# A change to a kernel

A Trainium2 kernel in raw Bass. Each change is traced through the code before it is run; then its result is given, and at the end why.

## The inputs

From the reference program:

~~~python
D_MODEL = 1024
BATCH = 1
SEQ = 256
DEPTH = 2
N_META = 16
N_EVEN = (DEPTH + 1) // 2
N_ODD = DEPTH // 2
EPS = 1e-6
CONV_CH = D_MODEL // 2
CONV_WIDTH = 31
SB_HEADS = 8
SB_HEAD_DIM = 64
SB_WIDTH = SB_HEADS * SB_HEAD_DIM
Q_BLOCK = 128
EVEN_IN = 2 * CONV_CH + 3 * SB_WIDTH
EVEN_MIX = CONV_CH + SB_WIDTH
LRU_WIDTH = 1408
LRU_BLOCKS = 16
LRU_BLOCK_DIM = LRU_WIDTH // LRU_BLOCKS
LRU_CONV_WIDTH = 4
LRU_C = 8.0
D_FF = 2688
N_EXPERTS = 8
TOP_K = 2
D_FF_EXPERT = 3584
kernel_name = 'hybrid_conv_stickbreak_rglru_moe'
_drawn_inputs = setup_inputs
def setup_inputs(seed: int = 0) -> dict:
    key = jax.random.key(seed)
    ks = list(jax.random.split(key, 40))
    D = D_MODEL
    PE, PO = N_EVEN, N_ODD
    def nrm(k, shape, scale):
        return scale * jax.random.normal(k, shape, jnp.float32)
    def gain(k, shape):
        return 1.0 + 0.05 * jax.random.normal(k, shape, jnp.float32)
    u = jax.random.uniform(ks[26], (PO, LRU_WIDTH), jnp.float32, 0.9, 0.999)
    p = u ** (1.0 / LRU_C)
    lru_lambda = jnp.log(p) - jnp.log1p(-p)
    return {
        'x': nrm(ks[0], (BATCH, SEQ, D), 1.0),
        'meta_tokens': nrm(ks[1], (N_META, D), 1.0),
        'mix_norm_even': gain(ks[2], (PE, D)),
        'w_in_even': nrm(ks[3], (PE, D, EVEN_IN), D ** -0.5),
        'conv_w': nrm(ks[4], (PE, CONV_WIDTH, CONV_CH), CONV_WIDTH ** -0.5),
        'conv_b': nrm(ks[5], (PE, CONV_CH), 0.01),
        'conv_ln_g': gain(ks[6], (PE, CONV_CH)),
        'conv_ln_b': nrm(ks[7], (PE, CONV_CH), 0.01),
        'q_norm_g': gain(ks[8], (PE, SB_HEAD_DIM)),
        'k_norm_g': gain(ks[9], (PE, SB_HEAD_DIM)),
        'w_out_even': nrm(ks[10], (PE, EVEN_MIX, D), EVEN_MIX ** -0.5),
        'ffn_norm_even': gain(ks[11], (PE, D)),
        'ffn_w_gate': nrm(ks[12], (PE, D, D_FF), D ** -0.5),
        'ffn_w_up': nrm(ks[13], (PE, D, D_FF), D ** -0.5),
        'ffn_w_down': nrm(ks[14], (PE, D_FF, D), D_FF ** -0.5),
        'mix_norm_odd': gain(ks[15], (PO, D)),
        'w_in_odd': nrm(ks[16], (PO, D, 2 * LRU_WIDTH), D ** -0.5),
        'lru_conv_w': nrm(ks[17], (PO, LRU_CONV_WIDTH, LRU_WIDTH), LRU_CONV_WIDTH ** -0.5),
        'lru_conv_b': nrm(ks[18], (PO, LRU_WIDTH), 0.01),
        'gate_r_w': nrm(ks[19], (PO, LRU_BLOCKS, LRU_BLOCK_DIM, LRU_BLOCK_DIM), LRU_BLOCK_DIM ** -0.5),
        'gate_r_b': nrm(ks[20], (PO, LRU_WIDTH), 0.01),
        'gate_i_w': nrm(ks[21], (PO, LRU_BLOCKS, LRU_BLOCK_DIM, LRU_BLOCK_DIM), LRU_BLOCK_DIM ** -0.5),
        'gate_i_b': nrm(ks[22], (PO, LRU_WIDTH), 0.01),
        'lru_lambda': lru_lambda,
        'w_out_odd': nrm(ks[23], (PO, LRU_WIDTH, D), LRU_WIDTH ** -0.5),
        'ffn_norm_odd': gain(ks[24], (PO, D)),
        'router_w': nrm(ks[25], (PO, D, N_EXPERTS), D ** -0.5),
        'moe_w_gate': nrm(ks[27], (PO, N_EXPERTS, D, D_FF_EXPERT), D ** -0.5),
        'moe_w_up': nrm(ks[28], (PO, N_EXPERTS, D, D_FF_EXPERT), D ** -0.5),
        'moe_w_down': nrm(ks[29], (PO, N_EXPERTS, D_FF_EXPERT, D), D_FF_EXPERT ** -0.5),
    }
def setup_inputs(seed=0):
    import zlib
    import numpy as np
    out = dict(_drawn_inputs(seed))
    spreads = {}
    factors = {'conv_ln_b': 3.759, 'q_norm_g': 2.806, 'gate_r_b': 31.391, 'gate_i_b': 8.0}
    for name, (base, spread) in spreads.items():
        noise = np.random.default_rng([zlib.crc32(name.encode()), seed]).standard_normal(out[name].shape)
        drawn = base * np.exp(spread * noise) if base else spread * noise
        out[name] = __import__('jax').numpy.asarray(drawn.astype(out[name].dtype))
    for name, factor in factors.items():
        out[name] = (out[name] * factor).astype(out[name].dtype)
    return out
~~~

## The kernel

This version passes the check below. Parts that the changes do not touch are left out, as marked.

~~~python
import numpy as np
import concourse.bass as bass
from concourse import mybir
from contextlib import ExitStack
F32 = mybir.dt.float32
F32R = mybir.dt.float32r
I32 = mybir.dt.int32
ALU = mybir.AluOpType
ACT = mybir.ActivationFunctionType
AX = mybir.AxisListType
D = 1024
SEQ = 256
META = 16
T = SEQ + META
KD = D // 128
# ... lines 16 to 28 left out
NE = 8
# ... lines 30 to 37 left out
for _name, _n in (("mix_norm_even", KD), ("ffn_norm_even", KD), ("mix_norm_odd", KD), ("conv_w", CONV_W * CT),
                  ("conv_b", CT), ("ln_g", CT), ("ln_b", CT), ("q_g", 1), ("k_g", 1), ("lru_conv_w", LRU_CONV * KL),
                  ("lru_conv_b", KL), ("r_b", KL), ("i_b", KL), ("lam", KL), ("router", KD * NE)):
# ... lines 41 to 44 left out
QC = 32
GROUPS = 128 // QC
# ... lines 47 to 49 left out
QCOUNT = tuple(T - q for q in QSTART)
QOFF = (0, QCOUNT[0], QCOUNT[0] + QCOUNT[1])
NS = sum(QCOUNT)
HIDE = 1e9
CON = {}
# ... lines 55 to 61 stand in the diff
RANK_OF_ITEM = (0, 4, 1, 5, 2, 6, 3, 7)
LARGE = 4
def shape_constants():
    c = np.zeros((128, NCON), np.float32)
    p = np.arange(128)[:, None]
    m = np.arange(128)[None, :]
    def put(name, a):
        c[:, CON[name][0]:CON[name][0] + CON[name][1]] = a
    put("ident", p == m)
    put("headblk", p // HD == m // HD)
    put("tri_ge", p >= m)
    put("tri_lt", p < m)
    put("iota", m)
# ... lines 75 to 79 left out
    put("hide", HIDE * (mask - 1))
    e = np.arange(NE)
    put("tie", (e[None, :] < e[:, None]).reshape(1, -1))
    put("erow", e[None, :])
# ... lines 84 to 89 stand in the diff
BAND_UNITS = [[m for m in (2 * j, 2 * j + 1) if m < KL] for j in range((KL + 1) // 2)]
BAND_TILES = [(m, g, i) for ms in BAND_UNITS for m in ms for g in range(2) for i in band_inputs(m)]
def unit_table():
    units = []
# ... lines 94 to 100 left out
    for c in range(CONV_PE, CT):
        units.append(("diag", c, GROUPS * SHIFTS, QC))
# ... lines 103 to 120 left out
    for k0 in range(0, KL, 2):
        units.append(("w_out_odd", k0, min(2, KL - k0), D))
# ... lines 123 to 135 left out
assert GROUPS * SHIFTS >= CONV_W > GROUPS * (SHIFTS - 1)
PAD = GROUPS * (SHIFTS - 1)
# ... lines 138 to 141 left out
PER_ITEM = 3 * sum(WIDTHS) * D // (128 * WIDTH)
# ... lines 143 to 153 left out
def n_units(s):
    return WIDTHS[s] * D // (128 * WIDTH)
# ... lines 156 to 169 left out
def trunk_kernel(nc, a, out):
    base = [(nc.sbuf_base + 63) // 64 * 64]
    ctx = ExitStack()
    def sb(name, shape, dt=F32):
        n = 4
        for s in shape[1:]:
            n *= s
        t = nc.alloc_sbuf_tensor_at(name, shape, dt, offset=base[0])
        base[0] += (n + 31) // 32 * 32
        return t
    with ctx:
# ... lines 181 to 186 left out
        ones = sb("ones", [128, 128])
        eps = sb("eps", [128, 1])
        lam_top = base[0]
        c4 = sb("c4", [128, KL])
        c8n = sb("c8n", [128, KL])
# ... lines 192 to 198 stand in the diff
        hn_hi = sb("hn_hi", [128, KD, T], F32R)
        hn_lo = sb("hn_lo", [128, KD, T], F32R)
        scr = sb("scr", [128, KD, T])
        rs = sb("rs", [128, 2, T])
# ... lines 203 to 205 left out
        base[0] = phase
        shifted = sb("shifted", [128, 2, GROUPS, PAD + T])
        tap_rows = sb("tap_rows", [128, GROUPS * SHIFTS, GROUPS * CT])
        assert base[0] <= phase + 2 * 4 * KD * T
        base[0] = phase + 2 * 4 * KD * T
# ... lines 211 to 222 left out
        base[0] = phase
# ... lines 224 to 230 left out
        base[0] = phase
# ... lines 232 to 236 left out
        gg = sb("gg", [128, KL, SEQ])
        base[0] += 4 * KL * (T - SEQ)
# ... lines 239 to 244 left out
        base[0] = hn_top + 2 * 4 * KD * T
        h_tok = sb("h_tok", [128, 2, D])
        base[0] = top + 4 * KD * T
        acc = sb("acc", [128, 2, D])
        sel_m = sb("sel_m", [128, 2, CHUNK])
        sel_t = sb("sel_t", [128, 2 * CHUNK])
        cmpa = sb("cmpa", [128, 2 * NE, NE])
        cmpb = sb("cmpb", [128, 2 * NE, NE])
        assert base[0] <= tt_end
        base[0] = tt_end
        gain = sb("gain", [128, D])
        assert base[0] <= hn_top + 2 * 4 * KD * T
        xs = sb("xs", [128, 2, D])
# ... lines 258 to 262 left out
        turn_top = base[0]
# ... lines 264 to 269 left out
        ys = sb("ys", [128, D])
        st = sb("st", [128, 16])
        lg = sb("lg", [128, 2, NE])
        rank = sb("rank", [128, 2, NE])
        chosen = sb("chosen", [128, 2, NE])
# ... lines 275 to 283 left out
        base[0] = lam_top
# ... lines 285 to 287 left out
        cap = sb("cap", [128, NE])
        pick = sb("pick", [128, MAX_EXTRA + 1, NE])
        assert base[0] <= lam_end
        base[0] = turn_top
        xnt = sb("xnt", [128, KD, SEQ])
# ... lines 293 to 298 stand in the diff
        assert base[0] <= hn_top
        base[0] = nc.sbuf_usable_end // 32 * 32 - 7 * 4 * WIDTH
        assert m_end <= base[0] and over_xb <= base[0] + 4 * WIDTH, (m_end, over_xb, base[0])
        over_xb_raw = sb("over_xb_raw", [128, WIDTH])
        over_gates_raw = [sb(f"over_gates_raw{i}", [128, WIDTH]) for i in range(6)]
# ... lines 304 to 309 left out
        P = ctx.enter_context(nc.psum_tensor("P", [128, 8, 512], F32))
        def cst(name):
            o, n = CON[name]
            return con[:, o:o + n]
        def v(name, i=0, n=1):
            o = VEC[name][0] + i
            return vec[:, o:o + n]
        def sem(name):
            return ctx.enter_context(nc.semaphore(name))
# ... lines 319 to 359 left out
            sem(n) for n in ("xb_ready", "xb_hi_ready", "xb_lo_ready", "gelu_ready", "gates_ready"))
        lam_exp, lam_ready = sem("lam_exp"), sem("lam_ready")
        conv_begun, tanh_ready, input_scaled, decay_ready, bscale_ready, xi_ready = (
            sem(n) for n in ("conv_begun", "tanh_ready", "input_scaled", "decay_ready", "bscale_ready", "xi_ready"))
# ... lines 364 to 371 stand in the diff
        selt_done, selt_ready = sem("selt_done"), sem("selt_ready")
        silu_ready, h_ready, turned, ht_hi_ready, ht_ready = (
            sem(n) for n in ("silu_ready", "h_ready", "turned", "ht_hi_ready", "ht_ready"))
        ys_ready, scattered, acc_added = (sem(n) for n in ("ys_ready", "scattered", "acc_added"))
# ... lines 376 to 411 left out
        def by_token(n, cols=slice(0, T)):
            return rs[:, 0:1, cols].to_broadcast([128, n, cols.stop - cols.start])
        def first_root(n):
            return rs0[:, :].unsqueeze(1).to_broadcast([128, n, T])
# ... lines 416 to 442 left out
        def _(sp):
            def load_taps():
                sp.wait_ge(tap_rows_set, 1)
                rows = tap_rows[:, :, :].rearrange("p (g r) x -> p g (r x)", g=GROUPS)
                for j in range(GROUPS):
                    r0 = 1 if j == GROUPS - 1 else 0
                    n = GROUPS * CT * (SHIFTS - 1 - r0) + CT
                    at = VEC["conv_w"][0] + (GROUPS - 2 - j + GROUPS * r0) * CT
                    for g in range(GROUPS):
                        sp.dma_start(rows[QC * j:QC * j + QC, g, GROUPS * CT * r0:GROUPS * CT * r0 + n],
                                     a["vec"][QC * g:QC * g + QC, at:at + n]).then_inc(tap_rows_in, 16)
            def shift_rows():
                sp.wait_ge(pad_set, 1)
                sp.wait_ge(uin_ready, 2)
                for j in range(GROUPS):
                    for g in range(GROUPS):
                        sp.dma_start(shifted[QC * j:QC * j + QC, :, g, PAD + j:PAD + T],
                                     uin[QC * g:QC * g + QC, CONV_PE:CT, 0:T - j]).then_inc(shifted_in, 16)
# ... lines 461 to 484 left out
            sp.dma_start(gain[:, :], a["gain"].to_broadcast([128, D])).then_inc(gain_in, 16)
# ... lines 486 to 489 left out
            def load_expert(i, e, first=False):
                def load(k, src, kk):
                    if first and k < 6:
                        sp.wait_ge(y_lo_ready, KL)
                    elif first and k < MOE_RAW - 1:
                        sp.wait_ge(unit_used, U_MOE + (k - 6) - RAW + 1)
                    elif first and k == MOE_RAW - 1:
# ... lines 497 to 515 left out
            sp.wait_ge(head_ready, 1)
# ... lines 517 to 520 left out
            sp.wait_ge(head_ready, 2)
# ... lines 522 to 531 left out
        def _(pool):
            pool.memset(ones[:, :], 1.0).then_inc(ones_set, 1)
            pool.memset(eps[:, :], EPS).then_inc(ones_set, 1)
            for i in range(2):
                u = U_DIAG + i
                if i == 0:
                    pool.wait_ge(con_in, 16)
                    pool.wait_ge(tap_rows_in, 16 * GROUPS * GROUPS)
# ... lines 540 to 546 left out
        def _(act):
            steps = [0]
            def step(ins):
                steps[0] += 1
                ins.then_inc(act_step, 1)
                act.wait_ge(act_step, steps[0])
            def split_hi(u):
# ... lines 554 to 557 left out
                act.activation(whi[u % HI][:, 0:w], raw[u % RAW][:, 0:w], ACT.Copy).then_inc(hi_ready, 1)
# ... lines 559 to 572 left out
            def first_high(half):
                act.wait_ge(raw_full[0] if half else first_in, 16)
                w = slice(unit_width(0) // 2 * half, unit_width(0) // 2 * (half + 1))
                act.activation(whi[0][:, w], raw[0][:, w], ACT.Copy).then_inc(hi_ready if half else first_hi, 1)
            def after(u):
# ... lines 578 to 611 left out
                elif U_FFN1 <= u < U_FFN2 and (u - U_FFN1) % 2 == 1:
# ... lines 613 to 619 left out
                    act.activation(hid_hi[:, 2 * j:2 * j + n], fh[:, 0:n], ACT.Copy).then_inc(ffn_hi, 1)
# ... lines 621 to 653 left out
                elif U_GELU <= u <= U_OUT_O:
# ... lines 655 to 657 left out
                    if u < U_OUT_O:
                        n = min(2, KL - 2 * g)
                        act.wait_ge(unit_used, u + 1)
                        act.activation(gg[:, 2 * g:2 * g + n], P[:, gelu_bank(g):gelu_bank(g) + n, 0:SEQ],
# ... lines 662 to 665 left out
            def value_rows(c):
                act.activation(vf[:, c], P[:, (4, 5, 0)[c], :], ACT.Copy, scale=rs_tok[:, c:c + 1]).then_inc(v_copied, 1)
            def attention():
# ... lines 669 to 681 left out
                def high(p):
                    act.wait_ge(pv_done, p + 1)
                    act.activation(mix_hi[:, CT + p], P[:, values_bank(p), 0:T], ACT.Copy).then_inc(attn_hi, 1)
# ... lines 685 to 706 left out
                for c in range(CT):
                    act.wait_ge(ln_silu, c + 1)
                    act.activation(mix_hi[:, c], uin[:, c], ACT.Copy).then_inc(ln_hi, 1)
# ... lines 710 to 721 left out
            def xb_high(j):
                n = min(2, KL - 2 * j)
                act.wait_ge(xb_ready, TAPS * (2 * j + n))
                act.activation(xb_hi[:, 2 * j:2 * j + n], xc[:, 2 * j:2 * j + n], ACT.Copy).then_inc(xb_hi_ready, 1)
# ... lines 726 to 729 left out
            def decay_roots():
                for ms in BAND_UNITS:
                    act.activation(tt[:, ms[0]:ms[0] + len(ms)], tt[:, ms[0]:ms[0] + len(ms)], ACT.Sqrt)\
                        .then_inc(bscale_ready, 1)
            def y_high(m):
                act.wait_ge(y_ready, m + 1)
                act.activation(xb_hi[:, m, 0:SEQ], tt[:, m, META:T], ACT.Copy).then_inc(y_hi_ready, 1)
# ... lines 737 to 768 left out
            def split_item_hi(i, k, after_small=False):
# ... lines 770 to 775 left out
                act.activation(whi[u % HI][:, :], moe_raw[k % MOE_RAW][:, :], ACT.Copy).then_inc(hi_ready, 1)
# ... lines 777 to 779 left out
                split_item_hi(0, k)
            def turned_copy(c, half):
                k = slice(4 * half, 4 * half + 4) if half is not None else slice(0, KD)
                return xnt[:, k, 128 * c:128 * c + 128], P[:, 2 * c:2 * c + 2, :].rearrange("p b (k t) -> p (b k) t", t=128)[:, k]
            def squares(c):
# ... lines 785 to 798 stand in the diff
            for c in range(2):
                act.activation(ex[:, c], lg[:, c], ACT.Exp, scale=st[:, 6 + c:7 + c], bias=st[:, 8 + c:9 + c])\
                    .then_inc(lexp_ready, 1)
            def gathered_rows(w):
                return P[:, 6:8, :].rearrange("p b (k t) -> p (b k) t", t=CHUNK)[:, :, 0:w]
            def xe_high(i):
                act.wait_ge(gathered, nth(i, 1, 1))
                act.activation(xe_hi[:, :, :], gathered_rows(CHUNK), ACT.Copy).then_inc(xe_hi_ready, 1)
            def xe_small(i):
                act.wait_ge(gathered, nth(i, 1, 1))
                act.activation(xe_f[:, :, :], gathered_rows(SMALL), ACT.Copy).then_inc(xe_ready, 1)
            for half in range(2):
                k = slice(4 * half, 4 * half + 4)
                act.wait_ge(gathered if half else gathered_half, 1)
                act.activation(xe_hi[:, k], gathered_rows(CHUNK)[:, k], ACT.Copy)\
                    .then_inc(xe_hi_ready if half else xe_hi_half, 1)
            def finish(i, was_small):
                act.wait_ge(unit_used, nth(i, PER_ITEM, U_MOE + PER_ITEM))
                if was_small:
                    act.activation(ys[:, 0:512], P[:, 4, :], ACT.Copy).then_inc(ys_ready, 1)
                else:
                    act.activation(ys[:, :].rearrange("p (b n) -> p b n", b=2), P[:, 4:6, :], ACT.Copy).then_inc(ys_ready, 1)
            def used(i, k):
                act.wait_ge(unit_used, nth(i, PER_ITEM, U_MOE + k + 1))
            def turn_high(i, s):
                act.wait_ge(turned, nth(i, STEPS, s + 1))
                act.activation(ht_hi[:, 0:WIDTHS[s]], turn_banks(s), ACT.Copy).then_inc(ht_hi_ready, 1)
            def sel_turned(i):
                act.wait_ge(selt_done, nth(i, 1, 1))
                act.activation(sel_t[:, :], P[:, 7, 0:2 * CHUNK], ACT.Copy).then_inc(selt_ready, 1)
            def small_turn_copy(i, s):
                act.wait_ge(turned, nth(i, STEPS, s + 1))
                act.activation(ht_f[:, 0:WIDTHS[s] // 2], small_turned(s), ACT.Copy).then_inc(ht_ready, 1)
            def large(i, first, after_small, whole=False):
# ... lines 833 to 835 left out
                for k in range(PER_ITEM):
                    if not (first and k < READY):
# ... lines 838 to 841 left out
                    for s in range(STEPS):
                        if done == u_unit(s) - 1:
                            used(i, done)
                            if not (first and s == 0):
# ... lines 846 to 875 left out
            act.wait_ge(head_ready, 2)
# ... lines 877 to 882 left out
        def _(dve):
            steps = [0]
            def step(ins):
                steps[0] += 1
                ins.then_inc(dve_step, 1)
                dve.wait_ge(dve_step, steps[0])
# ... lines 889 to 893 left out
            def inverse(dst, src, n, ready, at):
                dve.tensor_scalar(dst, src, 1.0 / n, EPS, ALU.mult, ALU.add).then_inc(ready, 1)
                dve.wait_ge(ready, at + 1)
                dve.reciprocal(dst, dst).then_inc(ready, 1)
# ... lines 898 to 912 left out
            def add_squares(n, c):
# ... lines 914 to 916 left out
                dve.tensor_tensor(scr[:, 0:2], scr[:, 0:2], scr[:, 2 * c:2 * c + 2], ALU.add).then_inc(sq_added, 1)
            conv_at = [0]
            def conv(n):
                for x in range(conv_at[0], min(conv_at[0] + n, CONV_PE * CONV_W)):
                    s, c = CONV_ORDER[x]
                    w = v("conv_w", (CONV_W - 1 - s) * CT + c)
                    if s == 0:
                        dve.tensor_scalar(cacc[:, c], uin[:, c], w, v("conv_b", c), ALU.mult, ALU.add)\
                            .then_inc(conv_step, 1)
                    else:
                        dve.wait_ge(conv_step, CONV_ORDER.index((s - 1, c)) + 1)
                        dve.scalar_tensor_tensor(out=cacc[:, c, s:T], in0=uin[:, c, 0:T - s], scalar=w,
                                                 in1=cacc[:, c, s:T], op0=ALU.mult, op1=ALU.add).then_inc(conv_step, 1)
                conv_at[0] = min(conv_at[0] + n, CONV_PE * CONV_W)
            def after(u):
# ... lines 932 to 992 left out
                elif U_FFN2 <= u < U_IN_O and (u - U_FFN2) % 3 == 2:
# ... lines 994 to 998 left out
                    dve.tensor_tensor(h[:, 2 * c:2 * c + 2], P[:, b:b + 2, 0:T], h[:, 2 * c:2 * c + 2], ALU.add)\
# ... lines 1000 to 1031 left out
            def attention():
                dve.wait_ge(con_in, 16)
                def masked(p):
                    dve.wait_ge(z_done, p + 1)
                    z = scores_bank(p)
                    for hd in range(2):
                        ins = dve.scalar_tensor_tensor(out=zm[:, p, hd], in0=P[:, z + hd, 0:NS],
                                                       scalar=HD ** -0.5, in1=cst("hide"), op0=ALU.mult, op1=ALU.add)
                    ins.then_inc(zm_ready, 1)
                def softplus(p):
                    dve.wait_ge(ln_ready, p + 1)
                    dve.wait_ge(zm_ready, p + 1)
                    dve.scalar_tensor_tensor(out=lx[:, p % 2], in0=zm[:, p], scalar=0.0, in1=lx[:, p % 2],
                                             op0=ALU.max, op1=ALU.add).then_inc(l_ready, 1)
# ... lines 1046 to 1048 left out
                def conv_result(i):
                    dve.wait_ge(unit_used, U_DIAG + i + 1)
                    dve.tensor_scalar(cacc[:, CONV_PE + i], P[:, taps_bank(i), 0:T], v("conv_b", CONV_PE + i), None, ALU.add)\
                        .then_inc(conv_copied, 1)
                def silu_row(c):
                    dve.wait_ge(ln_tanh, c + 1)
                    dve.scalar_tensor_tensor(out=uin[:, c], in0=scr[:, c], scalar=1.0, in1=uin[:, c],
                                             op0=ALU.add, op1=ALU.mult).then_inc(ln_silu, 1)
                def centre():
# ... lines 1058 to 1060 left out
                    for c in range(CT):
                        dve.scalar_tensor_tensor(out=cacc[:, c], in0=P[:, 0, 0:T], scalar=-1.0 / CONV_CH,
                                                 in1=cacc[:, c], op0=ALU.mult, op1=ALU.add).then_inc(xc_ready, 1)
# ... lines 1064 to 1088 left out
                    attn_low(p)
            def attn_low(j):
                dve.wait_ge(attn_hi, j + 1)
                dve.tensor_tensor(mix_lo[:, CT + j], P[:, values_bank(j), 0:T], mix_hi[:, CT + j].bitcast(F32),
# ... lines 1093 to 1099 stand in the diff
                dve.wait_ge(lam_exp, 1)
                step(dve.tensor_scalar(s, x, 2.0, None, ALU.add))
                step(dve.reciprocal(s, s))
                step(dve.tensor_tensor(s, s, x, ALU.mult))
                step(dve.tensor_tensor(s2, s, s, ALU.mult))
                terms = range(19, 1, -2)
                step(dve.tensor_scalar(q, s2, 1.0 / 21, 1.0 / 19, ALU.mult, ALU.add))
                for n in terms:
# ... lines 1108 to 1110 left out
                    step(dve.tensor_scalar(q, q, 1.0 / n, None, ALU.add))
                step(dve.tensor_tensor(q, q, s2, ALU.mult))
                step(dve.tensor_scalar(q, q, 1.0, 8.0, ALU.add, ALU.mult))
                step(dve.tensor_tensor(q, q, s, ALU.mult))
                step(dve.tensor_scalar(s2, v("lam", 0, KL), -4.0, 0.0, ALU.mult, ALU.max))
                step(dve.tensor_tensor(c4[:, :], q, s2, ALU.add))
                dve.tensor_scalar(c8n[:, :], c4[:, :], -2.0, None, ALU.mult).then_inc(lam_ready, 1)
            def lru_conv(u):
# ... lines 1119 to 1133 left out
                for s in range(1, LRU_CONV):
                    for t in range(n):
# ... lines 1136 to 1138 left out
                        dve.scalar_tensor_tensor(out=xc[:, m, s:T], in0=xn[:, t, 0:T - s],
                                                 scalar=v("lru_conv_w", (TAPS - s) * KL + m), in1=xc[:, m, s:T],
                                                 op0=ALU.mult, op1=ALU.add).then_inc(xb_ready, 1)
# ... lines 1142 to 1146 left out
            def scan_input(m):
                dve.wait_ge(xi_ready, m // 2 + 1)
                dve.wait_ge(decay_ready, m + 1)
                dve.scalar_tensor_tensor(out=ig[:, m], in0=rg[:, m], scalar=1.0, in1=ig[:, m],
                                         op0=ALU.add, op1=ALU.mult).then_inc(input_scaled, 1)
            def scan(m):
# ... lines 1153 to 1155 left out
                dve.tensor_tensor_scan(tt[:, m], rg[:, m], ig[:, m], 0.0, ALU.mult, ALU.add).then_inc(scanned, 1)
# ... lines 1157 to 1179 left out
            def y_low(m):
                dve.wait_ge(y_hi_ready, m + 1)
                dve.tensor_tensor(xb_lo[:, m, 0:SEQ], tt[:, m, META:T], xb_hi[:, m, 0:SEQ].bitcast(F32),
                                  ALU.subtract).then_inc(y_lo_ready, 1)
            dve.memset(tap_rows[:, :, :], 0.0).then_inc(tap_rows_set, 1)
            dve.memset(shifted[:, :, :, 0:PAD + GROUPS - 1], 0.0).then_inc(pad_set, 1)
# ... lines 1186 to 1197 left out
            dve.tensor_tensor(scr[:, 4:6], scr[:, 4:6], scr[:, 6:8], ALU.add).then_inc(sq_added, 1)
# ... lines 1199 to 1230 left out
            for c in range(2):
                if c == 0:
                    dve.wait_ge(out_half, 1)
                else:
# ... lines 1235 to 1267 stand in the diff
            for c in range(2):
                last = dve.tensor_scalar(sel_m[:, c], cst("iota"), 1.0, pos[:, c, 0:1], ALU.add, ALU.is_equal)
            last.then_inc(sel_ready, 1)
            step(dve.tensor_reduce(st[:, 10:12], lg[:, :, :], AX.X, ALU.max))
            dve.scalar_tensor_tensor(out=st[:, 8:10], in0=st[:, 10:12], scalar=-1.0, in1=st[:, 6:8],
                                     op0=ALU.mult, op1=ALU.mult).then_inc(lmax_ready, 1)
            def first_places():
                step(dve.tensor_scalar(pos[:, :, :], pos[:, :, :], -1.0, None, ALU.add))
                dve.wait_ge(counted, 1)
                step(dve.tensor_copy(count[:, :], P[:, 5, 0:NE]))
                dve.tensor_copy(item_pos[:, :, 0:1], pos[:, :, 0:1]).then_inc(pos_ready, 1)
                dve.wait_ge(pos_ready, 1)
            def gate_table():
                dve.wait_ge(lexp_ready, 2)
                step(dve.tensor_tensor(ex[:, :, :], ex[:, :, :], chosen[:, :, :], ALU.mult))
                step(dve.tensor_reduce(st[:, 12:14], ex[:, :, :], AX.X, ALU.add))
                step(dve.reciprocal(st[:, 14:16], st[:, 12:14]))
                for c in range(2):
                    last = dve.tensor_scalar(gates[:, c], ex[:, c], st[:, 14 + c:15 + c], None, ALU.mult)
                step(last)
                step(dve.tensor_copy(item_gate[:, :, 0:1], gates[:, :, 0:1]))
            def order_experts():
                n = tmp8[:, 0]
                step(dve.tensor_tensor(n, count[:, :], cst("first"), ALU.add))
                other = n.unsqueeze(1).to_broadcast([128, NE, NE])
                own = n.unsqueeze(2).to_broadcast([128, NE, NE])
                dve.tensor_tensor(cmpa[:, 0:NE], other, own, ALU.is_gt)
                step(dve.tensor_tensor(cmpb[:, 0:NE], other, own, ALU.is_equal))
                step(dve.tensor_tensor(cmpb[:, 0:NE], cmpb[:, 0:NE], cst("tie").rearrange("p (e j) -> p e j", e=NE),
                                       ALU.mult))
                step(dve.tensor_tensor(cmpa[:, 0:NE], cmpa[:, 0:NE], cmpb[:, 0:NE], ALU.add))
                step(dve.tensor_reduce(over[:, :], cmpa[:, 0:NE], AX.X, ALU.add))
                step(dve.tensor_scalar(cap[:, :], over[:, :], LARGE - 0.5, float(CHUNK - SMALL), ALU.is_lt, ALU.mult))
                dve.tensor_scalar(cap[:, :], cap[:, :], float(SMALL), None, ALU.add)
                step(dve.tensor_tensor(cmpa[:, NE:2 * NE - 1], over[:, :].unsqueeze(1).to_broadcast([128, NE - 1, NE]),
                                       cst("turn_of").rearrange("p (i e) -> p i e", e=NE), ALU.is_equal))
            def order_items():
                take = cmpa[:, NE:2 * NE - 1]
                for src, dst in ((pos, item_pos), (gates, item_gate)):
                    for c in range(2):
                        step(dve.tensor_tensor(cmpb[:, 0:NE - 1], src[:, c].unsqueeze(1).to_broadcast([128, NE - 1, NE]),
                                               take, ALU.mult))
                        step(dve.tensor_reduce(dst[:, c, 1:NE], cmpb[:, 0:NE - 1], AX.X, ALU.add))
                step(dve.tensor_tensor(cmpb[:, 0:NE - 1], cst("erow").unsqueeze(1).to_broadcast([128, NE - 1, NE]), take,
                                       ALU.mult))
                step(dve.tensor_reduce(head_f[0:1, 1:NE], cmpb[0:1, 0:NE - 1], AX.X, ALU.add))
                dve.tensor_copy(head_i[0:1, 1:NE], head_f[0:1, 1:NE]).then_inc(head_ready, 1)
            def further_chunks():
                step(dve.tensor_tensor(over[:, :], count[:, :], cap[:, :], ALU.is_gt))
                step(dve.tensor_tensor_scan(cum[:, :], over[:, :], cst("zero8"), 0.0, ALU.add, ALU.add))
# ... lines 1318 to 1322 left out
                step(dve.tensor_tensor(pos[:, :, :], pos[:, :, :], cap[:, :].unsqueeze(1).to_broadcast([128, 2, NE]),
                                       ALU.subtract))
            def further_chunk(j):
                for src, dst in ((pos, item_pos), (gates, item_gate)):
# ... lines 1327 to 1329 left out
                    step(dve.tensor_reduce(dst[:, :, NE + j:NE + j + 1], tmp8[:, :, :], AX.X, ALU.add))
                step(dve.tensor_tensor(tmp8[:, 0], pick[:, j], cst("erow"), ALU.mult))
                step(dve.tensor_reduce(head_f[0:1, NE + j:NE + j + 1], tmp8[0:1, 0], AX.X, ALU.add))
                if j == MAX_EXTRA:
                    dve.tensor_copy(head_i[0:1, NE:ITEMS], head_f[0:1, NE:ITEMS])
                    dve.tensor_copy(head_i[0:1, 0:1], head_f[0:1, 0:1]).then_inc(head_ready, 1)
            def make_sel(i, small):
                for c in range(2):
                    where = item_pos[:, c, bass.ds(nth(i, 1, 0), 1)]
                    if small:
                        last = dve.tensor_scalar(sel_m[:, c].rearrange("p (r m) -> p r m", m=SMALL),
                                                 cst("iota")[:, 0:SMALL].unsqueeze(1).to_broadcast([128, 2, SMALL]),
                                                 where, None, ALU.is_equal)
                    else:
                        last = dve.tensor_scalar(sel_m[:, c], cst("iota"), where, None, ALU.is_equal)
# ... lines 1345 to 1357 left out
            def finish_add(i):
                for n in range(4):
# ... lines 1360 to 1362 left out
                    dve.scalar_tensor_tensor(out=part, in0=P[:, scatter_bank(n), :],
                                             scalar=item_gate[:, c, bass.ds(nth(i, 1, 0), 1)], in1=part,
                                             op0=ALU.mult, op1=ALU.add).then_inc(acc_added, 1)
# ... lines 1366 to 1372 left out
            def large(i, b, first, next_small, after_small, whole=False):
                if after_small:
                    xe_low(b)
                for k in range(PER_ITEM):
                    if not (first and k < READY_LO):
                        split_item_lo(b, k)
                    if first and k == 8:
                        gate_table()
                    if first and k == 10:
                        order_experts()
                    if first and k == 12:
                        order_items()
                    if first and k == 14:
                        further_chunks()
                    if first and k in range(16, 16 + 2 * (MAX_EXTRA + 1), 2):
# ... lines 1388 to 1425 left out
            dve.wait_ge(head_ready, 2)
# ... lines 1427 to 1432 left out
        def _(pe):
# ... lines 1434 to 1545 left out
            def taps(u):
                i = u - U_DIAG
                if i == 0:
                    pe.wait_ge(shifted_in, 16 * GROUPS * GROUPS)
# ... lines 1550 to 1584 left out
            def conv_mean():
# ... lines 1586 to 1588 left out
                for c in range(CT):
                    last = pe.matmul(P[:, 0, 0:T], ones[:, :], cacc[:, c], start=c == 0, stop=c == CT - 1)
                last.then_inc(mean_done, 1)
            def conv_variance():
                for c in range(CT):
                    pe.wait_ge(xsq_ready, c + 1)
                    last = pe.matmul(P[:, 1, 0:T], ones[:, :], scr[:, c], start=c == 0, stop=c == CT - 1)
# ... lines 1596 to 1616 left out
            for u in range(U_FFN1, U_FFN2):
# ... lines 1618 to 1622 left out
                first = 1 if u == U_FFN1 else None
                features(u, hn_hi, hn_lo, pair(u), norm=first, sums=first)
# ... lines 1625 to 1635 left out
            def turn_residual(c):
# ... lines 1637 to 1639 left out
                for k in range(KD):
                    last = pe.matmul(P[:, 6 + k // 4, 128 * (k % 4):128 * (k % 4) + 128],
                                     h[:, k, META + 128 * c:META + 128 * c + 128], cst("ident"), is_transpose=True,
                                     start=True, stop=True)
                last.then_inc(turned_h, 1)
            for u in range(U_IN_O, U_BAND):
# ... lines 1646 to 1654 left out
                first = 2 if n == 0 else None
                features(u, hn_hi, hn_lo, xb_bank(n), norm=first, sums=first)
# ... lines 1657 to 1685 left out
            for u in range(U_OUT_O, U_MOE):
                pe.wait_ge(lo_ready, splits(u))
                for kk in range(UNITS[u][2]):
                    m = 2 * (u - U_OUT_O) + kk
                    pe.wait_ge(y_lo_ready, m + 1)
                    for c in range(2):
                        if m == 0:
                            pe.wait_ge(gelu_ready, 3 + c)
                        for half in range(2):
                            at = D * kk + 512 * half
# ... lines 1696 to 1698 left out
                        if m == KL - 1 and c == 0:
                            last.then_inc(out_half, 1)
                last.then_inc(unit_used, 1)
            pe.wait_ge(gelu_ready, (KL + 1) // 2)
            for c in range(2):
                pe.wait_ge(h2_ready, c + 1)
                for k in range(KD):
                    last = pe.matmul(P[:, 2 * c + k // 4, 128 * (k % 4):128 * (k % 4) + 128],
                                     acc[:, c, 128 * k:128 * k + 128], cst("ident"), is_transpose=True, start=True, stop=True)
                    if k % 4 == 3:
                        last.then_inc(xt_done, 1)
# ... lines 1710 to 1726 stand in the diff
                pe.wait_ge(sel_ready, nth(i, 1, 1))
                for k in range(KD):
                    for c in range(2):
                        last = pe.matmul(P[:, 6 + k // 4, 128 * (k % 4):128 * (k % 4) + n],
                                         xs[:, c, 128 * k:128 * k + 128], sel_m[:, c, 0:n], start=c == 0, stop=c == 1)
                    if first and k == KD // 2 - 1:
# ... lines 1733 to 1749 left out
            def turn_sel(i, first):
                if not first:
                    pe.wait_ge(acc_added, nth(i, 4, 0))
                for c in range(2):
                    last = pe.matmul(P[:, 7, 128 * c:128 * c + 128], sel_m[:, c], cst("ident"),
                                     is_transpose=True, start=True, stop=True)
                last.then_inc(selt_done, 1)
            def large_in(b, unit, s, bank, first=False):
                kk_n = KD // n_units(s)
                for q in range(n_units(s)):
                    if first and kk_n * q == KD // 2:
# ... lines 1761 to 1769 left out
            def turn(i, s):
# ... lines 1771 to 1775 left out
                for n in range(WIDTHS[s] // 128):
                    last = pe.matmul(turn_banks(s)[:, 128 * n:128 * n + 128], tile_of(hb, n),
                                     cst("ident"), is_transpose=True, start=True, stop=True)
                last.then_inc(turned, 1)
            def large_down(i, b, s):
                pe.wait_ge(ht_ready, nth(i, STEPS, s + 1))
                for q in range(n_units(s)):
                    w_hi, w_lo = taken(b, d_unit(s) + q)
                    for kk in range(2):
                        n = 2 * q + kk
                        for o in range(2):
                            w = slice(D * kk + 512 * o, D * kk + 512 * o + 512)
# ... lines 1788 to 1792 left out
            def large(i, b, first, next_small, after_small, whole=False):
                if first:
# ... lines 1795 to 1797 left out
                for s in range(STEPS):
                    if s >= 1:
                        pe.wait_ge(silu_ready, nth(i, STEPS, s))
                    large_in(b, g_unit(s), s, 0, first and s == 0)
# ... lines 1802 to 1807 left out
                    if s == 0:
                        turn_sel(i, first)
# ... lines 1810 to 1831 left out
            def small_turn(i, s):
# ... lines 1833 to 1837 left out
                for n in range(WIDTHS[s] // 256):
                    last = pe.matmul(small_turned(s)[:, 128 * n:128 * n + 128], tile_of(hb, n),
                                     cst("ident"), is_transpose=True, start=True, stop=True)
                last.then_inc(turned, 1)
            def small_down(i, s):
                pe.wait_ge(ht_ready, nth(i, STEPS, s + 1))
                tiles = WIDTHS[s] // 128
                for q in range(n_units(s)):
                    w = arrived(i, d_unit(s) + q)
                    for kk in range(2):
                        n = 2 * q + kk
                        x = 128 * (n % (tiles // 2)) + SMALL * (n // (tiles // 2))
                        for b in range(2):
                            at = D * kk + 512 * b
# ... lines 1852 to 1882 left out
            pe.wait_ge(head_ready, 2)
# ... lines 1884 to 1891 left out
def kernel(**inputs):
# ... lines 1893 to 1897 left out
    def put(name, value):
        at, n = VEC[name]
        vecs[:, at:at + n] = value
# ... lines 1901 to 1937 left out
~~~

## The check

Each version is built for the chip and then run in the instruction-level simulator with its race detector on. The run must end, and the outputs must be finite and agree with the reference within bounds. A version can fail by a data race, a semaphore race, a deadlock, NaN or inf, wrong values, a read of memory that it has not written, or a refusal by the build. The simulator fills memory that was never written with NaN and refuses most reads of bytes that still belong to an earlier tile. The race detector takes semaphore waits and drains, with what follows from them, as order. Queue order serves between TensorE's matmuls and transposes, except in the row-tile case below; on another engine it does not order a compute instruction's write after an earlier compute instruction's read, whatever the distance. It also counts as data races, when nothing orders them, two engines on one PSUM bank and 32-partition quadrant, reads included; two matmuls from different row tiles of one tiling mode into one bank and quadrant; and two Pool instructions in which different Q7 cores both read or both write the same 16 partitions, the cores being counted from each operand's start partition. A wait on an engine's compute instruction covers its earlier compute instructions. Most reads of SBUF or PSUM bytes last written under another tensor's name are refused, padding included.

## Change 1, to the kernel above

~~~diff
--- before.py
+++ after.py
@@ -55,7 +55,7 @@
 _at = 0
 for _name, _n in (("ident", 128), ("headblk", 128), ("tri_ge", 128), ("tri_lt", 128), ("iota", 128),
                   ("hide", NS), ("tie", NE * NE), ("erow", NE), ("zero8", NE),
-                  ("first", NE), ("turn_of", (NE - 1) * NE), ("quarter", QC)):
+                  ("first", NE), ("turn_of", (NE - 1) * NE), ("quarter", QC), ("eighth", NE)):
     CON[_name] = (_at, _n)
     _at += _n
 NCON = _at
@@ -84,6 +84,7 @@
     put("first", 1000.0 * (e[None, :] == 0))
     put("turn_of", np.repeat(np.array(RANK_OF_ITEM[1:]), NE)[None, :])
     put("quarter", p % QC == np.arange(QC)[None, :])
+    put("eighth", p % QC == e[None, :])
     return c
 def band_inputs(m):
     return [i for i in (m - 1, m, m + 1) if 0 <= i < KL]
@@ -192,7 +193,7 @@
         half_ln = sb("half_ln", [128, 2 * CT])
         sp_t = sb("sp_t", [128, 4, KL])
         lam_end = base[0]
-        router_g = sb("router_g", [128, KD, NE])
+        router_g = sb("router_g", [128, KD, QC])
         top = base[0]
         h = sb("h", [128, KD, T])
         hn_top = base[0]
@@ -293,6 +294,8 @@
         assert base[0] <= row_top
         base[0] = row_top
         sq = sb("sq", [128, D])
+        base[0] = turn_top - 4 * SEQ
+        logit_part = sb("logit_part", [128, SEQ])
         base[0] = top
         silu = sb("silu", [128, 1024])
         hb = sb("hb", [128, 1024])
@@ -364,8 +367,8 @@
         scanned, y_ready, y_hi_ready, y_lo_ready = sem("scanned"), sem("y_ready"), sem("y_hi_ready"), sem("y_lo_ready")
         h2_ready, h2_sq, h2_inv, h2_root, xs_ready = (
             sem(n) for n in ("h2_ready", "h2_sq", "h2_inv", "h2_root", "xs_ready"))
-        out_half, xt_done, xt_act, xt_dve, logits_done, lmax_ready, lexp_ready, chosen_ready, slots_done, counted, pos_ready, head_ready = (
-            sem(n) for n in ("out_half", "xt_done", "xt_act", "xt_dve", "logits_done", "lmax_ready", "lexp_ready",
+        out_half, xt_done, xt_act, xt_dve, part_done, part_copied, logits_done, lmax_ready, lexp_ready, chosen_ready, slots_done, counted, pos_ready, head_ready = (
+            sem(n) for n in ("out_half", "xt_done", "xt_act", "xt_dve", "part_done", "part_copied", "logits_done", "lmax_ready", "lexp_ready",
                              "chosen_ready", "slots_done", "counted", "pos_ready", "head_ready"))
         gathered_half, xe_hi_half, xe_half = sem("gathered_half"), sem("xe_hi_half"), sem("xe_half")
         sel_ready, gathered, xe_hi_ready, xe_ready = (sem(n) for n in ("sel_ready", "gathered", "xe_hi_ready", "xe_ready"))
@@ -785,14 +788,22 @@
                 act.wait_ge(h2_ready, c + 1)
                 act.activation(sq[:, :], acc[:, c], ACT.Square, accum_out=st[:, c:c + 1]).then_inc(h2_sq, 1)
                 act.wait_ge(h2_sq, c + 1)
+            def root(c):
+                act.wait_ge(h2_inv, 2 * c + 2)
+                act.activation(st[:, 6 + c:7 + c], st[:, 4 + c:5 + c], ACT.Sqrt).then_inc(h2_root, 1)
+            def part_copy(c):
+                act.wait_ge(part_done, c + 1)
+                act.activation(logit_part[:, 128 * c:128 * c + 128], P[:, 5, 128 * c:128 * c + 128], ACT.Copy).then_inc(part_copied, 1)
             squares(0)
             act.wait_ge(xt_done, 2)
             act.activation(*turned_copy(0, None), ACT.Copy).then_inc(xt_act, 1)
-            squares(1)
             act.wait_ge(xt_done, 3)
             act.activation(*turned_copy(1, 0), ACT.Copy).then_inc(xt_act, 1)
-            act.wait_ge(h2_inv, 2)
-            act.activation(st[:, 6:8], st[:, 4:6], ACT.Sqrt).then_inc(h2_root, 1)
+            root(0)
+            part_copy(0)
+            part_copy(1)
+            squares(1)
+            root(1)
             for k in range(3, READY):
                 split_item_hi(0, k)
             act.wait_ge(lmax_ready, 1)
@@ -1093,7 +1104,8 @@
                                   ALU.subtract).then_inc(attn_lo, 1)
             def gained_router():
                 dve.wait_ge(gain_k_in, 16)
-                dve.tensor_tensor(router_g[:, :, :], v("router", 0, KD * NE).rearrange("p (k e) -> p k e", e=NE),
+                dve.memset(router_g[:, :, NE:QC], 0.0)
+                dve.tensor_tensor(router_g[:, :, 0:NE], v("router", 0, KD * NE).rearrange("p (k e) -> p k e", e=NE),
                                   gain_k[:, :].unsqueeze(2).to_broadcast([128, KD, NE]), ALU.mult).then_inc(router_ready, 1)
             def decay_rates():
                 x, s, s2, q = (sp_t[:, n] for n in range(4))
@@ -1235,33 +1247,35 @@
                     dve.wait_ge(unit_used, U_MOE)
                 dve.tensor_tensor(acc[:, c].rearrange("p (b n) -> p b n", b=2), P[:, 4 + 2 * c:6 + 2 * c, :],
                                   h_tok[:, c].rearrange("p (b n) -> p b n", b=2), ALU.add).then_inc(h2_ready, 1)
+            dve.wait_ge(h2_sq, 1)
+            inverse(st[:, 4:5], st[:, 0:1], D, h2_inv, 0)
             dve.wait_ge(xt_done, 4)
             dve.tensor_copy(xnt[:, 4:8, 128:256], P[:, 3, :].rearrange("p (k t) -> p k t", k=4)).then_inc(xt_dve, 1)
-            tie = cst("tie").rearrange("p (e j) -> p e j", e=NE)
-            def choose(c):
-                a, b = cmpa[:, NE * c:NE * c + NE], cmpb[:, NE * c:NE * c + NE]
-                dve.wait_ge(logits_done, c + 1)
-                step(dve.tensor_copy(lg[:, c], P[:, 4 + c, 0:NE]))
-                other = lg[:, c].unsqueeze(1).to_broadcast([128, NE, NE])
-                own = lg[:, c].unsqueeze(2).to_broadcast([128, NE, NE])
+            def choose():
+                both = [128, 2, NE, NE]
+                a, b = (x[:, :, :].rearrange("p (c e) j -> p c e j", c=2) for x in (cmpa, cmpb))
+                tie = cst("tie").rearrange("p (e j) -> p e j", e=NE).unsqueeze(1).to_broadcast(both)
+                dve.wait_ge(logits_done, 1)
+                step(dve.tensor_copy(lg[:, :, :], P[:, 4, 0:2 * NE].rearrange("p (c e) -> p c e", c=2)))
+                other = lg[:, :, :].unsqueeze(2).to_broadcast(both)
+                own = lg[:, :, :].unsqueeze(3).to_broadcast(both)
                 dve.tensor_tensor(a, other, own, ALU.is_gt)
                 step(dve.tensor_tensor(b, other, own, ALU.is_equal))
                 step(dve.tensor_tensor(b, b, tie, ALU.mult))
                 step(dve.tensor_tensor(a, a, b, ALU.add))
-                step(dve.tensor_reduce(rank[:, c], a, AX.X, ALU.add))
-                dve.tensor_scalar(chosen[:, c], rank[:, c], 1.5, None, ALU.is_lt).then_inc(chosen_ready, 1)
+                step(dve.tensor_reduce(rank[:, :, :], a, AX.X, ALU.add))
+                dve.tensor_scalar(chosen[:, :, :], rank[:, :, :], 1.5, None, ALU.is_lt).then_inc(chosen_ready, 1)
             def normed(c):
-                dve.wait_ge(h2_root, 1)
+                dve.wait_ge(h2_root, c + 1)
                 dve.wait_ge(gain_in, 16)
                 dve.scalar_tensor_tensor(out=xs[:, c], in0=acc[:, c], scalar=st[:, 6 + c:7 + c], in1=gain[:, :],
                                          op0=ALU.mult, op1=ALU.mult).then_inc(xs_ready, 1)
+            normed(0)
+            choose()
             dve.wait_ge(h2_sq, 2)
-            inverse(st[:, 4:6], st[:, 0:2], D, h2_inv, 0)
-            choose(0)
-            choose(1)
-            normed(0)
+            inverse(st[:, 5:6], st[:, 1:2], D, h2_inv, 2)
             normed(1)
-            dve.wait_ge(chosen_ready, 2)
+            dve.wait_ge(chosen_ready, 1)
             dve.wait_ge(slots_done, 1)
             step(dve.scalar_tensor_tensor(out=pos[:, :, :], in0=P[:, 4, 0:2 * NE].rearrange("p (c e) -> p c e", c=2),
                                           scalar=1.0, in1=chosen[:, :, :], op0=ALU.add, op1=ALU.mult))
@@ -1710,17 +1724,21 @@
             pe.wait_ge(router_ready, 1)
             for c in range(2):
                 pe.wait_ge(xt_act, c + 1)
-                for k in range(KD):
-                    if c == 1 and k == 4:
+                for r in range(KD // GROUPS):
+                    if c == 1 and r == 1:
                         pe.wait_ge(xt_dve, 1)
-                    last = pe.matmul(P[:, 4 + c, 0:NE], xnt[:, k, 128 * c:128 * c + 128],
-                                     router_g[:, k], start=k == 0, stop=k == KD - 1)
-                last.then_inc(logits_done, 1)
+                    for g in range(GROUPS):
+                        last = pe.matmul(P[QC * g:QC * g + QC, 5, 128 * c:128 * c + 128], router_g[:, GROUPS * r + g],
+                                         xnt[:, GROUPS * r + g, 128 * c:128 * c + 128],
+                                         start=r == 0, stop=r == KD // GROUPS - 1)
+                last.then_inc(part_done, 1)
+            for c in range(2):
+                pe.wait_ge(part_copied, c + 1)
+                last = pe.matmul(P[:, 4, NE * c:NE * c + NE], logit_part[:, 128 * c:128 * c + 128], cst("eighth"), start=True, stop=True)
+            last.then_inc(logits_done, 1)
             pe.wait_ge(chosen_ready, 1)
-            pe.matmul(P[:, 4, 0:NE], cst("tri_lt"), chosen[:, 0], start=True, stop=True)
-            pe.wait_ge(chosen_ready, 2)
-            pe.matmul(P[:, 4, NE:2 * NE], ones[:, :], chosen[:, 0], start=True, stop=False)
-            pe.matmul(P[:, 4, NE:2 * NE], cst("tri_lt"), chosen[:, 1], start=False, stop=True).then_inc(slots_done, 1)
+            pe.matmul(P[:, 4, 0:2 * NE], cst("tri_lt"), chosen[:, :, :].rearrange("p c e -> p (c e)"), start=True, stop=False)
+            pe.matmul(P[:, 4, NE:2 * NE], ones[:, :], chosen[:, 0], start=False, stop=True).then_inc(slots_done, 1)
             pe.matmul(P[:, 5, 0:NE], ones[:, :], chosen[:, 0], start=True, stop=False)
             pe.matmul(P[:, 5, 0:NE], ones[:, :], chosen[:, 1], start=False, stop=True).then_inc(counted, 1)
             def gather(i, n, first=False):
~~~

### Trace

1. The diff in order.
- CON gains "eighth" (NE=8 columns), and its put sets p % 32 == e. NCON grows by 8.
- router_g goes from [128,8,8] to [128,8,32], 256 to 1024 bytes per partition.
- New SBUF tensor logit_part [128,256] at turn_top - 1024.
- New semaphores part_done and part_copied.
- ACT: `root(c)` and `part_copy(c)` are added, and squares(1) moves behind both part copies. `part_copy` reads PSUM bank 5, columns 128c to 128c+127, all partitions.
- DVE: a memset of the router_g padding, an inverse and a normed per half, and one `choose()` on [128,2,8,8] views reading bank 4.
- PE: router products go to bank 5 as four column tiles, a fold through "eighth" goes to bank 4 columns 0:16, and the slot counts are rewritten in bank 4.

2. Constant and fold arithmetic. `router_g[:, GROUPS * r + g]` is a [128,32] stationary operand and xnt is [128,128] moving, so the output is 32 partitions by 128 tokens at P[32g..32g+31, 5]. For r=0 k is 0..3 and for r=1 k is 4..7, so each quadrant sums two k tiles. The fold has logit_part as lhsT (128 rows by 128 tokens) and eighth as rhs (128 by 8). Token t, expert e receives rows e, 32+e, 64+e and 96+e, which is all eight k tiles. Rows 8..31 of each quadrant are zero from the memset and meet zero in eighth, so no NaN enters there.

3. Are the padding zeros ordered before the PE reads? The memset and the product are both on DVE, and the product raises router_ready. PE has `pe.wait_ge(router_ready, 1)`, and a wait on that instruction covers the earlier one. The two DVE writes touch disjoint columns, 8:32 and 0:8.

4. has_written bits in bank 5. For c=0, r=0 each g has start and clears only its own quadrant, and r=1 adds. For c=1 the start clears the quadrant's bits again, but c=0's sums are finished and the data stays. All four tiles use K=128 and differ only in column, so they are not different row tiles. The accumulation is sound.

5. Bank 5 between engines. PE writes columns 0:128 for c=0 and 128:256 for c=1, while ACT reads columns 0:128 in `part_copy(0)`. The columns are disjoint, but the bank and all four quadrants are the same. The Trainium skill's PSUM page says a TensorE write and a ScalarE read on one bank and quadrant collide even at disjoint columns. Is c=1 of PE held until part_copy(0) is over?
- PE, c=0: waits xt_act >= 1, issues eight matmuls, and the last raises part_done to 1.
- PE, c=1: waits xt_act >= 2, issues four matmuls (r=0, g=0..3) into bank 5, waits xt_dve >= 1, issues four more, and part_done becomes 2.
- ACT: turned_copy(0) gives xt_act 1, turned_copy(1,0) gives xt_act 2, then root(0) waits h2_inv >= 2, then part_copy(0) waits part_done >= 1 and reads bank 5.
The xt_act value of 2 comes from an instruction before part_copy(0), so it does not put PE behind the copy. xt_dve comes from DVE's tensor_copy, behind waits on h2_sq, h2_inv and xt_done, none of which follows part_copy(0).

6. The reverse direction: is part_copy(0) held until c=1 has finished? Its wait is `act.wait_ge(part_done, c + 1)` with c=0, so value 1 suffices, and that is reached before any c=1 matmul. root(0) needs only DVE's first inverse, which follows h2_sq 1. The first `pe.wait_ge(part_copied, c + 1)` stands after both trips of the part loop. Neither direction is ordered. The replaced code wrote `P[:, 4 + c, 0:NE]`, a bank per half, so a read of half 0 and a write of half 1 did not share a bank.

7. Timing makes the overlap plausible too. As soon as c=0's last matmul completes, ACT may start its read while PE streams four 128-column matmuls into the same bank.

8. Bank 4 afterwards. The folds for both c stand before logits_done 1, and DVE's lg copy waits for it. PE's next bank 4 matmul waits chosen_ready 1, raised after the copy. The tri_lt matmul starts on columns 0:16 and the ones matmul adds onto 8:16, giving the same sum as before. The counted matmuls write bank 5 after part_copied 2. These are ordered.

9. Inverse counts: the first call takes h2_inv to 1 and 2, and the second, with at=2, waits for 3 and ends at 4. root(0) waits 2 and root(1) waits 4. normed(c) waits h2_root c+1. The lmax step reads st[:, 6:8] after normed(1)'s wait for 2. All values match.

10. A cycle? DVE's choose needs logits_done, which needs part_copied 2, which needs root(0), which needs h2_inv 2, raised before choose. squares(1) waits on nothing from choose. DVE's `wait_ge(h2_sq, 2)` follows choose, while ACT reaches squares(1) after part_copy(1). No cycle appears.

11. Operands and space. The [128,2,8,8] broadcasts carry three free dimensions in SBUF. logit_part is written by ACT before PE reads it through part_copied. Which tensors lie under turn_top - 1024 is in left-out lines, so that overlap stays open. The 800 bytes of growth cannot be summed against the hidden layout.

12. Weighing. The unordered pair in steps 5 and 6 exists on every schedule: PE's c=1 matmuls into bank 5 against ACT's part_copy(0) from bank 5, in all four quadrants. The hidden layout is only a possible fault. The forecast is a data race by PSUM bank conflict.

Verdict before the run: it fails with a data race (chance of passing: 4 in 100).

### Result

The version failed with a data race.

~~~text
PsumBankConflict: PSUM bank conflict (core 0): Activation READ(P) and the earlier PE WRITE(P) both use PSUM bank 5, partitions 0-31, and nothing orders them: the earlier instruction is PE instruction #3236 and engine Activation is only synchronized with PE instructions through #3235.
Prior Instruction I-8313 :  PE Matmult wait:S[xt_act]>=2 out=[dt.float32@P_set+2688:[[4096, 32], [1, 128]]] in=[dt.float32@xnt_144_set+128:[[2048, 128], [1, 128]], dt.float32@router_g_77_set:[[256, 128], [1, 32]]] start_tensor_calc=True stop_tensor_calc=False tile_size=(128, 32) tile_position=(0, 0) 
Current Instruction I-2163 : ACT Activation wait:S[part_done]>=1 out=[dt.float32@logit_part_146_set:[[256, 128], [1, 128]]] in=[dt.float32@P_set+2560:[[4096, 128], [1, 128]], 0, 1, 0] func=ActivationFunctionType.Copy  update:S[part_copied]++1
~~~

## Trying a fix

Steps 5 and 6 found this. PE #3236 is the first `c=1` product, behind `xt_act` 2; `part_copy(0)`, behind `part_done` 1, covers PE only through #3235. Both use bank 5. A bank per half, `4 + c`, separates them without a further wait.

~~~diff
--- before.py
+++ after.py
@@ -794,5 +794,5 @@
             def part_copy(c):
                 act.wait_ge(part_done, c + 1)
-                act.activation(logit_part[:, 128 * c:128 * c + 128], P[:, 5, 128 * c:128 * c + 128], ACT.Copy).then_inc(part_copied, 1)
+                act.activation(logit_part[:, 128 * c:128 * c + 128], P[:, 4 + c, 128 * c:128 * c + 128], ACT.Copy).then_inc(part_copied, 1)
             squares(0)
             act.wait_ge(xt_done, 2)
@@ -1729,5 +1729,5 @@
                         pe.wait_ge(xt_dve, 1)
                     for g in range(GROUPS):
-                        last = pe.matmul(P[QC * g:QC * g + QC, 5, 128 * c:128 * c + 128], router_g[:, GROUPS * r + g],
+                        last = pe.matmul(P[QC * g:QC * g + QC, 4 + c, 128 * c:128 * c + 128], router_g[:, GROUPS * r + g],
                                          xnt[:, GROUPS * r + g, 128 * c:128 * c + 128],
                                          start=r == 0, stop=r == KD // GROUPS - 1)
~~~

PE's second half writes bank 5 while ACT reads bank 4. The first fold enters bank 4 only after `part_copied` 1, the counts enter bank 5 only after `part_copied` 2, and `h2_ready` orders the earlier residual reads of both banks. No semaphore count or space total changes. The remaining risk is a second fault: `logit_part` may overlie bytes still in use in the left-out layout. That is possible, but a pass is likelier. Chance of passing: 80 in 100.

The patched version passed the check.

The run confirms that bank 4 for half 0 and bank 5 for half 1 pass the whole check; it was not run on a chip. The patch cures the fault: no wait is added, so the copy of half 0 may still overlap PE's second half. It gives up only the packing of both halves' products into one bank. The two edits were tested together, and the printed code shows no other place to mend. The pass also clears the layout that the forecast left as a risk.

## Why change 1 failed

Two engines may not use one PSUM bank and 32-partition quadrant without an order between them, reads included, even at disjoint columns. The stated check and the Trainium skill's page on PSUM both say so. Before the change, `P[:, 4 + c, 0:NE]` gave each half its own bank.

A chip would be exposed too (not run). The same page reports `PSUM_COLLISION`, with wrong data for colliding reads, when a TensorE write and a ScalarE read overlap on one bank and quadrant.

The trace in hindsight. The forecast was right, and steps 5 and 6 decided it. Recounted: eight matmuls per half, `h2_inv` reaching 2 and then 4, and 768 + 32 = 800 bytes of growth all hold. Step 11 left the bytes under `turn_top - 4 * SEQ` open because lines were left out. The patched version keeps that placement and the same sizes, so the simulator accepts both. It also keeps the fold, the slot counts and the wait order that steps 2, 8 and 10 closed. Bank 4 now holds half 0's products too, and the `part_copied` 1 wait puts the first fold behind their copy.

To carry over. When a change packs two halves into one PSUM bank and another engine copies out the first half, check by bank and quadrant, not by column, that a wait keeps TensorE's second-half writes apart from that copy.
